# A change to a kernel

A Trainium2 kernel in raw Bass. Each change is traced through the code before it is run; then its result is given, and at the end why.

## The inputs

From the reference program:

~~~python
D_MODEL = 1024
BATCH = 1
SEQ = 1024
DEPTH = 2
N_MIXERS = 2
EPS = 1e-6
A_HEADS = 16
A_KV_HEADS = 4
A_HEAD_DIM = D_MODEL // A_HEADS
A_WIDTH = A_HEADS * A_HEAD_DIM
A_KV_WIDTH = A_KV_HEADS * A_HEAD_DIM
WINDOW = 128
BLOCK = WINDOW
A_IN = 2 * A_WIDTH + 2 * A_KV_WIDTH
B_HEADS = 8
B_HEAD_K = 128
B_HEAD_V = 128
B_KW = B_HEADS * B_HEAD_K
B_VW = B_HEADS * B_HEAD_V
CONV_WIDTH = 5
CHUNK = 64
B_IN = 2 * B_KW + 2 * B_VW + 4 * B_HEADS
kernel_name = "hybrid_swa_sink_alibi_gated_deltanet_bidir"
_drawn_inputs = setup_inputs
def setup_inputs(seed: int = 0) -> dict:
    key = jax.random.key(seed)
    ks = jax.random.split(key, 16)
    f32 = jnp.float32
    nrm = lambda k, shape, scale: jax.random.normal(k, shape, f32) * scale
    dt = jnp.exp(jax.random.uniform(ks[10], (2, B_HEADS), f32, np.log(1e-3), np.log(1e-1)))
    return {
        "x": jax.random.normal(ks[0], (BATCH, SEQ, D_MODEL), f32),
        "attn_norm": 1.0 + nrm(ks[1], (D_MODEL,), 0.02),
        "attn_w_in": nrm(ks[2], (D_MODEL, A_IN), D_MODEL ** -0.5),
        "attn_sink": nrm(ks[3], (A_HEADS,), 0.5),
        "attn_w_out": nrm(ks[4], (A_WIDTH, D_MODEL), A_WIDTH ** -0.5),
        "delta_norm": 1.0 + nrm(ks[5], (D_MODEL,), 0.02),
        "delta_w_in": nrm(ks[6], (D_MODEL, B_IN), D_MODEL ** -0.5),
        "delta_conv": nrm(ks[7], (CONV_WIDTH, 2 * B_KW + B_VW), CONV_WIDTH ** -0.5),
        "delta_a_log": jnp.log(jax.random.uniform(ks[8], (2, B_HEADS), f32, 1.0, 16.0)),
        "delta_dt_bias": dt + jnp.log(-jnp.expm1(-dt)),
        "delta_out_norm": 1.0 + nrm(ks[9], (B_HEAD_V,), 0.02),
        "delta_w_out": nrm(ks[11], (B_VW, D_MODEL), B_VW ** -0.5),
        "final_norm": 1.0 + nrm(ks[12], (D_MODEL,), 0.02),
    }
def setup_inputs(seed=0):
    import zlib
    import numpy as np
    out = dict(_drawn_inputs(seed))
    spreads = {}
    factors = {'attn_norm': 8.0,
     'attn_sink': 5.942,
     'delta_norm': 23.98,
     'delta_out_norm': 40.32,
     'final_norm': 8.338}
    for name, (base, spread) in spreads.items():
        noise = np.random.default_rng([zlib.crc32(name.encode()), seed]).standard_normal(out[name].shape)
        drawn = base * np.exp(spread * noise) if base else spread * noise
        out[name] = __import__('jax').numpy.asarray(drawn.astype(out[name].dtype))
    for name, factor in factors.items():
        out[name] = (out[name] * factor).astype(out[name].dtype)
    return out
~~~

## The kernel

This version passes the check below. Parts that the changes do not touch are left out, as marked.

~~~python
import concourse.bass as bass
from concourse import mybir
from contextlib import ExitStack
F32 = mybir.dt.float32
F32R = mybir.dt.float32r
I32 = mybir.dt.int32
ALU = mybir.AluOpType
ACT = mybir.ActivationFunctionType
AX = mybir.AxisListType
P = 128
SEQ, D = 1024, 1024
NT = SEQ // P
KT = D // P
HALF = 512
EPS = 1e-6
NEG = -1e30
A_HEADS, A_GROUPS, DH = 16, 4, 64
HPG = A_HEADS // A_GROUPS
W0_TILES = 5
B_HEADS = 8
W1_TILES = 4
FIN_EARLY = 10
FIN_HEADS = 6
BLK = 16
LV0 = 4
XR = 3
def hybrid_encoder_kernel(nc, x, w0, wout0, w1, wba, wout1, norm0, norm1, normf, sink, convw, alog, dtb, onorm, out):
    ctx = ExitStack()
    with ctx:
        def sb(name, shape, dt=F32):
            return ctx.enter_context(nc.sbuf_tensor(name, shape, dt))
        def sem(name):
            return ctx.enter_context(nc.semaphore(name))
# ... lines 34 to 37 left out
        stat = sb("stat", [P, 6, NT])
# ... lines 39 to 43 left out
        ARENA = 52096
        arena_at = nc.sbuf_base
        arena = sb("arena", [P, ARENA])
        top = [0]
        def take(shape):
            n = 1
            for s in shape:
                n *= s
            a = arena[:, top[0]:top[0] + n]
            top[0] += n
            assert top[0] <= ARENA, top[0]
            names = "abcdef"[:len(shape)]
            if len(shape) == 1:
                return a
            return a.rearrange(f"p ({' '.join(names)}) -> p {' '.join(names)}",
                               **{c: s for c, s in zip(names[:-1], shape[:-1])})
        def take_rounded(name, shape):
            t = nc.alloc_sbuf_tensor_at(name, [P] + shape, F32R, offset=arena_at + 4 * top[0])
            take(shape)
            return t
        hn_hi = take_rounded("hn_hi", [KT, SEQ])
        hn_lo = take_rounded("hn_lo", [KT, SEQ])
        HN_END = top[0]
        w0_hi = take_rounded("w0_hi", [2, KT, P])
        w0_lo = take_rounded("w0_lo", [2, KT, P])
        ring0 = take([2, KT, P])
        gate_a = take([2, SEQ])
        top[0] = HN_END
        wout = take([KT, D])
        WOUT_END = top[0]
        kz_b = take([SEQ])
        vtok_b = take([NT, DH])
        gate_b = take([2, SEQ])
        bias = take([HPG, 3 * P])
        pr_at = top[0]
        pr = take([2 * HPG, 3 * P])
        pT = take([3, HALF])
        wba_s = pT[:, 0, 0:KT * 32].rearrange("p (k e) -> p k e", e=32)
        oT = take([KT, SEQ])
        kz_a, kvT = oT[:, KT - 2], oT[:, KT - 1]
        xr = take([XR, D])
        qT = take([2, 2, SEQ])
        xn_of = (qT[:, 1], qT[:, 0])
# ... lines 87 to 90 left out
        sinkb = take([A_HEADS])
        distm = take([3 * P])
        disti = pr[:, 0, :].bitcast(I32)
        spare_at = top[0]
        spare = take([3 * 4 * P])
        vtok_a = spare[:, 0:NT * DH].rearrange("p (c m) -> p c m", c=NT)
        kz, vtok, gateT0 = (kz_a, kz_b), (vtok_a, vtok_b), (gate_a, gate_b)
        hn_half0 = nc.alloc_sbuf_tensor_at("hn_half", [P, 4, 4, P], F32, offset=arena_at + 4 * (pr_at + 2 * 3 * P))
        hn_half1 = nc.alloc_sbuf_tensor_at("hn_half1", [P, 3, 4, P], F32, offset=arena_at + 4 * spare_at)
        assert 2 * 3 * P + 4 * HALF <= 2 * HPG * 3 * P
        def hn_half(q):
            return hn_half0[:, q % 4] if q < 2 * NT else hn_half1[:, q % 3]
        top[0] = HN_END
        q_c = take([SEQ])
        k_c = take([2, SEQ])
# ... lines 106 to 120 left out
        ET = take([2, NT, P])
        wn_at = top[0]
        wn = take([2, NT, P])
        S = take([2, P])
        O1 = take([NT, P])
        baT = O1.rearrange("p c k -> p (c k)")[0:32, :]
        R = take([2, P])
# ... lines 128 to 149 left out
        top[0] = 0
        wout_e = take([KT, D])
        oT_e = take([KT, SEQ])
        top[0] = L1_REST
        gfb = take([D])
        x1r = take([2, D])
        top[0] = HN_END
        ytile = take([2, D])
        ysq = take([D])
        top[0] = WOUT_END
        early_sum = take([FIN_EARLY, HALF])
        assert top[0] <= L1_REST
        bank = [ctx.enter_context(nc.psum_tensor(f"bank{i}", [P, HALF], F32)) for i in range(8)]
        x1_d = nc.dram_tensor("x1_scratch", [P, NT, D], F32).ap()
        oT_d = nc.dram_tensor("oT_scratch", [B_HEADS, P, SEQ], F32).ap()
        gc_d = nc.dram_tensor("gc_scratch", [B_HEADS, 16 * P], F32).ap()
        ld_x = [sem(f"ld_x{t}") for t in range(NT)]
# ... lines 167 to 169 left out
        w0_rounded = sem("w0_rounded")
        w0_split = sem("w0_split")
# ... lines 172 to 175 left out
        hi_done = sem("hi_done")
        st_o = sem("st_o")
        ld_oT = sem("ld_oT")
        ld_fin = [sem(f"ld_fin{i}") for i in range(FIN_HEADS // 2)]
        part_full = sem("part_full")
        part_done = sem("part_done")
        ld_wout = [sem(f"ld_wout0_{i}") for i in range(3)]
        silu0_done = sem("silu0_done")
        ld_wout1 = sem("ld_wout1")
        ld_gf = sem("ld_gf")
        ld_gc = sem("ld_gc")
        ld_x1 = [sem("ld_x1a"), sem("ld_x1b")]
        st_x1 = sem("st_x1")
# ... lines 189 to 194 left out
        xn_done = sem("xn_done")
        xT_done = sem("xT_done")
        hn_done = sem("hn_done")
        acc_full = sem("acc_full")
# ... lines 199 to 208 left out
        o_done = sem("o_done")
        op_full = sem("op_full")
        x1_half = sem("x1_half")
# ... lines 212 to 275 left out
        def above_zero(value):
            return not isinstance(value, int) or value > 0
        def bc(ap, n, axis=1):
            v = ap.unsqueeze(axis)
            shape = list(v.shape)
            shape[axis] = n
            return v.to_broadcast(shape)
        def key_tiles(n):
            return [k for k in (n - 1, n, n + 1) if 0 <= k < NT]
        def tiles_before(n):
            return sum(len(key_tiles(m)) for m in range(n))
        PT_PER_GROUP = tiles_before(NT)
        def layer0_order():
            ev = []
            put = lambda *es: ev.extend(es)
            def use(g, i, hf):
                items = [[("proj", g, i, hf, k)] for k in range(KT)]
                items[-1].append(("evict", g, i, hf))
                tile = g * W0_TILES + i + 2
                if hf == 1 and tile < A_GROUPS * W0_TILES:
                    items[-1] += [("rnd", tile), ("split", tile)]
                return items
            def vt(g, i):
                return [[("vt", g, i), ("vtc", g, i)]]
            stream = []
            def fill(n):
                for _ in range(min(n, len(stream))):
                    put(*stream.pop(0))
# ... lines 304 to 325 left out
            def group_stream(g):
                items = use(g, 3, 1) + use(g, 4, 1)
                if g < A_GROUPS - 1:
                    nxt = use(g + 1, 0, 0) + use(g + 1, 0, 1) + vt(g + 1, 0) + vt(g + 1, 1)
                    nxt += use(g + 1, 1, 0) + use(g + 1, 1, 1) + use(g + 1, 2, 0) + use(g + 1, 2, 1)
                    nxt[KT + 2].append(("kz", g + 1, 0))
                    nxt[2 * KT + 4].append(("kz", g + 1, 1))
                    items += nxt + use(g + 1, 3, 0) + use(g + 1, 4, 0)
                return items
            def op_items(t):
                orders = [(hf, j) for hf in range(2) for j in (4, 5, 6, 7, 0, 1, 2, 3)]
                if t == 0:
                    orders = [(hf, j) for j0 in (4, 0) for hf in range(2) for j in range(j0, j0 + 4)]
                items = [[("op", t, hf, j)] for hf, j in orders]
                seen = [0, 0]
                for it, (hf, j) in zip(items, orders):
                    seen[hf] += 1
                    if seen[hf] == KT:
                        it.append(("add", t, hf))
                items[-1].append(("sq", 1, t))
                if t >= 1:
                    items[4].append(("nrm", 1, t - 1))
                    items[8] += [("ntr", 1, t - 1, 0), ("nout", 1, t - 1, 0), ("nhi", 1, t - 1, 0), ("nlo", 1, t - 1, 0)]
                    items[11] += [("ntr", 1, t - 1, 1), ("nout", 1, t - 1, 1), ("nhi", 1, t - 1, 1), ("nlo", 1, t - 1, 1)]
                return items
            STEPS = A_GROUPS * NT
            put(("bias", 0), ("log", 0, 0), ("mask", 0, 0))
            for B in range(STEPS + 1):
                g, n = B // NT, B % NT
# ... lines 355 to 359 left out
                    quota, share = 8, (1, 1, 1, 1, 2)
                else:
                    quota, share = 16, (2, 2, 2, 2, 3)
                if 2 <= B - (A_GROUPS - 1) * NT < NT + 1:
                    stream += op_items(B - (A_GROUPS - 1) * NT - 2)
                before = len(stream)
                if B < STEPS:
                    put(("log", B, 1), ("mask", B, 1), ("neg", B))
# ... lines 368 to 372 left out
                        fill(share[1 + i])
                if B < STEPS:
                    put(("exp", B))
                    if n == 0:
                        put(("silu0", g, 0))
                    if n == 2:
                        put(("silu0", g, 1))
# ... lines 380 to 388 left out
                fill(quota - (before - len(stream)))
                if n == NT - 1 and g < A_GROUPS - 1:
                    assert not stream, (B, len(stream))
            stream += op_items(NT - 1)
            fill(len(stream) - 8)
            put(("w1rnd", 0), ("w1split", 0), ("w1rnd", 1), ("w1split", 1))
            fill(len(stream))
# ... lines 396 to 398 left out
            for hf in range(2):
                put(("nhi", 1, NT - 1, hf), ("nlo", 1, NT - 1, hf))
            return ev
        AEV = layer0_order()
        def rank_of(keys):
            return {k: r for r, k in enumerate(keys)}
        ACC = rank_of([e for e in AEV if e[0] == "vt" or (e[0] == "proj" and e[4] == 0)])
        TR = rank_of([e[1:] for e in AEV if e[0] == "tr"])
        OP = rank_of([e[1:3] for e in AEV if e[0] == "add"])
        LAST_PROJ = [e[1:] for e in AEV if e[0] == "evict"][-1]
        SILU0 = rank_of([e[1:] for e in AEV if e[0] == "silu0"])
        KZ = rank_of([e[1:] for e in AEV if e[0] == "kz"])
        def acc_rank(g, i, hf):
            return ACC["proj", g, i, hf, 0]
        def acc_emptied(r):
            return acc_free[r % 2], r // 2 + 1
        def s_bank(hd):
            return bank[2 + hd % 2]
        def pT_bank(r):
            return bank[4 + r % 2]
        def ntr_bank(layer, t, hf):
            if layer == 0:
                return bank[4 + 2 * (t % 2) + hf]
            return bank[4] if t == NT - 1 and hf == 1 else bank[7]
        TILES = [("K", 0), ("Q", 0), ("V", 0), ("K", 1), ("V", 1)]
# ... lines 424 to 427 left out
        NTILES = len(TILES)
        FIN_TILES = [5, 0, 1, 2, 6, 3, 4, 7]
# ... lines 430 to 432 left out
            def f(n):
                for e in stream[:n]:
                    ev.append(e)
                    if e[2:] == (1, KT - 1) and e[1] + 2 < NTILES:
                        ev.append(("ws", e[1] + 2))
                del stream[:n]
# ... lines 439 to 442 left out
            def fe(n):
                for items in early[:n]:
                    ev.extend(items)
                del early[:n]
            def put(*events):
                ev.extend(events)
            def conv(part, h, *taps):
                if h < B_HEADS:
                    ev.extend(("conv", part, h, j) for j in taps)
            def stage(what, h):
                ev.extend((what, h, rnd, p) for rnd in range(2) for p in range(2))
            def sub_pieces(h):
                return ([("sub", h, "t"), ("sub", h, "m", 0), ("sub", h, "m", 1), ("sub", h, "m", 2), ("sub", h, "m", 3)]
                        + [("sub", h, "j", j) for j in range(BLK - 1)] + [("sub", h, "r", n) for n in range(4)] + [("sub", h, "o")])
            def spread(h):
                return [("init", h, rnd, p) for rnd in range(2) for p in range(2)]
# ... lines 459 to 562 left out
        EV = layer1_order()
        def by_dve(t):
            return t % 4 == 0 and t >= 8
        def gate_of(h):
            return k_c[:, 0] if h == B_HEADS - 1 else gateT1
        def w_key(e):
            return e[:3] + (0,) if e[0] == "proj" else e
        W_BANK, W_USE, W_DONE = {}, {}, {}
# ... lines 571 to 583 left out
        def w_bank(e):
            return bank[W_BANK[w_key(e)]]
        def evicted(e):
            return W_free[W_BANK[w_key(e)]], W_USE[w_key(e)]
        conv_rank = {e[1:3]: n + 1 for n, e in enumerate([e for e in EV if e[0] == "conv" and e[3] == 4])}
        silu_rank = {e[1:3]: n + 1 for n, e in enumerate([e for e in EV if e[0] == "silu"])}
        def raw_of(part, h):
            return raw_first if (part, h) == ("K", 1) else raw[:, 1 if part == "Q" else 0]
        def raw_reader(part, h):
            return {"K": ("V", h - 1 if h > 1 else -1), "Q": ("Q", h - 1), "V": ("K", h) if h != 1 else ("V", 0)}[part]
        def conv_dst(part, h):
            return {"K": k_c[:, h % 2], "Q": q_c, "V": v_c}[part]
        def fin_bank(u):
            return bank[(2, 3, 4, 5, 0, 1)[u % 6]]
        def tri_bank(rnd, p):
            return bank[2 + 2 * rnd + p]
        def tri64(b):
            return b.rearrange("p (f c i) -> p f c i", f=2, c=4)
        def unit_group(rnd, p):
            d = p
            lo = 4 * rnd if d == 0 else 4 * (1 - rnd)
            return d, lo
        def first_o1(s):
            return s <= 3 or s == NT - 1
        def o1_act(s):
            return sum(2 for i in range(1, s + 1) if first_o1(i))
        def o1_dve(s):
            return sum(2 for i in range(1, s + 1) if not first_o1(i))
        O1_ACT, O1_DVE = o1_act(NT - 1), o1_dve(NT - 1)
        def by4(b):
            return b.rearrange("p (c k) -> p c k", k=P)
        block = ctx.enter_context(nc.Block())
        @block.sync
        def _(sp):
# ... lines 618 to 623 left out
            for t in range(XR, NT):
# ... lines 625 to 634 left out
                if t == XR + 1:
                    for i in range(2):
                        sp.wait_ge(w0_split, i + 1)
                        sp.dma_start(ring0[:, i], w0[0, 2 + i]).then_inc(ld_w[i], 16)
            for tile in range(4, A_GROUPS * W0_TILES):
                sp.wait_ge(w0_split, tile - 1)
                sp.dma_start(ring0[:, tile % 2], w0[tile // W0_TILES, tile % W0_TILES]).then_inc(ld_w[tile % 2], 16)
            sp.wait_ge(xn_done, NT)
            for t in range(XR):
                sp.dma_start(xr[:, t, :], x[:, t, :]).then_inc(ld_x[t], 16)
            sp.wait_ge(w0_split, A_GROUPS * W0_TILES)
            sp.dma_start(wout[:, 4:6], wout0[:, 4:6]).then_inc(ld_wout[0], 16)
            sp.wait_ge(o_done, (A_GROUPS - 1) * NT)
            sp.dma_start(wout[:, 6:8], wout0[:, 6:8]).then_inc(ld_wout[1], 16)
            sp.wait_ge(acc_full, acc_rank(*LAST_PROJ) + 1)
            sp.dma_start(wout[:, 0:4], wout0[:, 0:4]).then_inc(ld_wout[2], 16)
            for t in range(NT):
                if t == NT - 2:
                    for i in range(2):
                        sp.wait_ge(pv_full, A_GROUPS * NT)
                        sp.wait_ge(o_done, A_GROUPS * NT)
                        sp.dma_start(ring1[:, i], w1[0, i]).then_inc(ld_v[i], 16)
                sp.wait_ge(x1_half, 2 * t + 2)
                sp.dma_start(x1_d[:, t, :], xr[:, t % XR, :]).then_inc(st_x1, 16)
                if t + XR < NT:
                    sp.wait_ge(st_x1, 16 * (t + 1))
                    sp.wait_ge(xn_done, NT + t + 1)
                    sp.dma_start(xr[:, t % XR, :], x[:, t + XR, :]).then_inc(ld_x[t + XR], 16)
            for i in range(2):
                sp.wait_ge(w_split, i + 1)
                part, h = TILES[i + 2]
# ... lines 666 to 719 left out
        def _(pool):
# ... lines 721 to 726 left out
            gp.affine_select(out=bandm, in_=bandm, compare_op=ALU.is_ge, fill=NEG, base=0,
                             pattern=[[1, 3 * P]], channel_multiplier=-1).then_inc(pch, 1)
            pool.wait_ge(pch, 3)
            gp.affine_select(out=bandm, in_=bandm, compare_op=ALU.is_ge, fill=NEG, base=2 * P,
                             pattern=[[-1, 3 * P]], channel_multiplier=1).then_inc(consts, 1)
            gp.iota(disti, pattern=[[1, 3 * P]], base=-P, channel_multiplier=-1).then_inc(consts, 1)
            pool.wait_ge(consts, 3)
            for e in AEV:
                if e[0] == "nlo":
                    layer, t, hf = e[1:]
                    q = 2 * (NT * layer + t) + hf
                    tok, ks = slice(t * P, (t + 1) * P), slice(4 * hf, 4 * hf + 4)
                    pool.wait_ge(hi_done, q + 1)
                    gp.tensor_tensor(hn_lo[:, ks, tok], hn_half(q), hn_hi[:, ks, tok].bitcast(F32),
                                     ALU.subtract).then_inc(hn_done, 1)
                elif e[0] == "split":
                    tile = e[1]
                    pool.wait_ge(w0_rounded, tile + 1)
                    gp.tensor_tensor(w0_lo[:, tile % 2], ring0[:, tile % 2], w0_hi[:, tile % 2].bitcast(F32),
                                     ALU.subtract).then_inc(w0_split, 1)
                elif e[0] == "w1split":
                    i = e[1]
                    pool.wait_ge(w_rounded, i + 1)
                    gp.tensor_tensor(w_lo[:, i], ring1[:, i], w_hi[:, i].bitcast(F32), ALU.subtract).then_inc(w_split, 1)
            pool.wait_ge(l1_ready, 1)
            pool.wait_ge(hn_done, 4 * NT)
            for d in range(2):
                gp.memset(emask[:, d], 0.0).then_inc(pch, 1)
                gp.memset(cum[:, d], 1.0).then_inc(pch, 1)
            for j in range(2):
                gp.memset(raw[:, j, 0:2], 0.0)
                gp.memset(raw[:, j, SEQ + 2:SEQ + 4], 0.0).then_inc(consts, 1)
            gp.memset(raw_first[:, 0:2], 0.0)
            gp.memset(raw_first[:, SEQ + 2:SEQ + 4], 0.0).then_inc(consts, 1)
# ... lines 761 to 792 left out
        def _(act):
            sc = nc.scalar
            for e in AEV:
                if e[0] == "sq":
                    layer, t = e[1:]
                    n = NT * layer + t
                    if layer == 0:
                        act.wait_ge(ld_x[t], 16)
                    else:
                        act.wait_ge(x1_half, 2 * t + 2)
                    if above_zero(2 * (n - 1)):
                        act.wait_ge(xT_done, 2 * (n - 1))
                    sc.activation(xn_of[layer][:, t % 2], xr[:, t % XR], ACT.Square,
                                  accum_out=stat[:, 0, t:t + 1]).then_inc(sq_done, 1)
                    act.wait_ge(ms_done, n + 1)
                    sc.activation(stat[:, 2, t:t + 1], stat[:, 1, t:t + 1], ACT.Sqrt).then_inc(rt_done, 1)
                elif e[0] == "nhi":
                    layer, t, hf = e[1:]
                    q = 2 * (NT * layer + t) + hf
                    act.wait_ge(half_done, q + 1)
                    sc.activation(hn_hi[:, 4 * hf:4 * hf + 4, t * P:(t + 1) * P], hn_half(q), ACT.Copy).then_inc(hi_done, 1)
                elif e[0] == "rnd":
                    tile = e[1]
                    act.wait_ge(ld_w[tile % 2], 16 * (tile // 2 + 1))
                    if tile >= 2:
                        act.wait_ge(acc_full, acc_rank((tile - 2) // W0_TILES, (tile - 2) % W0_TILES, 1) + 1)
                    sc.activation(w0_hi[:, tile % 2], ring0[:, tile % 2], ACT.Copy).then_inc(w0_rounded, 1)
                elif e[0] == "evict":
                    g, i, hf = e[1:]
                    r = acc_rank(g, i, hf)
                    sl = slice(hf * HALF, (hf + 1) * HALF)
                    act.wait_ge(acc_full, r + 1)
                    if i == 0:
                        if g > 0:
# ... lines 827 to 841 left out
                elif e[0] == "exp":
                    B = e[1]
# ... lines 844 to 874 left out
            def full(e):
                act.wait_ge(W_full, W_DONE[w_key(e)])
                return w_bank(e), W_free[W_BANK[w_key(e)]]
# ... lines 878 to 1008 left out
        def _(dve):
            ve = nc.vector
            links = [0]
            def link(ins):
                links[0] += 1
                ins.then_inc(dch, 1)
                dve.wait_ge(dch, links[0])
            for h in range(A_HEADS):
                ve.memset(slopes[:, h:h + 1], -float(2.0 ** (-8.0 * (h + 1) / A_HEADS)))
            for e in AEV:
                if e[0] == "nrm":
                    layer, t = e[1:]
                    n = NT * layer + t
                    dve.wait_ge(sq_done, n + 1)
                    ve.tensor_scalar(stat[:, 1, t:t + 1], stat[:, 0, t:t + 1], 1.0 / D, EPS, ALU.mult, ALU.add).then_inc(ms_done, 1)
                    dve.wait_ge(rt_done, n + 1)
                    link(ve.reciprocal(stat[:, 2, t:t + 1], stat[:, 2, t:t + 1]))
                    ve.tensor_scalar(xn_of[layer][:, t % 2], xr[:, t % XR], stat[:, 2, t:t + 1], None, ALU.mult).then_inc(xn_done, 1)
                elif e[0] == "nout":
                    layer, t, hf = e[1:]
                    q = 2 * (NT * layer + t) + hf
                    if q == 0:
                        dve.wait_ge(ld_g0, 16)
                    dve.wait_ge(xT_done, q + 1)
                    back = 4 if layer == 0 else 3
                    if q >= back:
                        dve.wait_ge(hn_done, q - back + 1)
                    ve.tensor_tensor(hn_half(q), ntr_bank(layer, t, hf).rearrange("p (k i) -> p k i", i=P),
                                     bc((g0, g1)[layer][:, 4 * hf:4 * hf + 4], P, 2), ALU.mult).then_inc(half_done, 1)
                elif e[0] == "dist":
                    dve.wait_ge(ld_small, 16 * 7)
# ... lines 1040 to 1080 left out
                elif e[0] == "neg":
                    B = e[1]
# ... lines 1083 to 1085 left out
                elif e[0] == "norm":
                    B = e[1]
# ... lines 1088 to 1095 left out
                elif e[0] == "gate":
                    B = e[1]
                    g, m = B // NT, B % NT
                    dve.wait_ge(pv_full, B + 1)
                    if m % 4 == 0:
                        dve.wait_ge(silu0_done, SILU0[g, m // 4] + 1)
                    ve.tensor_tensor(oT[:, 2 * g:2 * g + 2, m * P:(m + 1) * P], bank[6][:, 0:2 * P].rearrange("p (j q) -> p j q", j=2),
                                     gateT0[g % 2][:, :, m * P:(m + 1) * P], ALU.mult).then_inc(o_done, 1)
                elif e[0] == "add":
                    t, hf = e[1:]
                    u = 2 * t + hf
                    sl = slice(hf * HALF, (hf + 1) * HALF)
                    dve.wait_ge(op_full, u + 1)
                    dve.wait_ge(ld_x[t], 32)
                    ve.tensor_tensor(xr[:, t % XR, sl], bank[u % 2][:], xr[:, t % XR, sl], ALU.add).then_inc(x1_half, 1)
            dve.wait_ge(hn_done, 4 * NT)
            dve.wait_ge(st_x1, 16 * NT)
            ve.memset(rq2, 0.0).then_inc(l1_ready, 1)
            iv, jv = vpp[:, 0].bitcast(I32), vpp[:, 1].bitcast(I32)
            def level_rows(d):
                link(ve.tensor_tensor(vpp[:, 6 + d], vpp[:, 4], cum[:, 1 - d], ALU.mult))
                for rows in quads:
                    link(ve.scalar_tensor_tensor(lev4[rows, d], vpp[rows, 6 + d, rows], -1.0, ident[rows, rows],
                                                 ALU.mult, ALU.subtract))
                    for rnd in range(2):
                        link(ve.tensor_copy(inE[rows, rnd, d], bc(ident[rows, rows], 4)))
# ... lines 1122 to 1144 left out
            def by_chunk(ap):
                return ap.rearrange("p (c e) -> p c e", e=16)
# ... lines 1147 to 1165 left out
            def full(e):
                dve.wait_ge(W_full, W_DONE[w_key(e)])
                return w_bank(e), W_free[W_BANK[w_key(e)]]
            def gram_rows(e, bank_of, part):
                h, g, cc = e[1:]
                c = 4 * g + cc
                for d in range(2):
                    u = 8 * d + c
                    ins = ve.scalar_tensor_tensor(wq[:, d, c, part], bank_of[:, cc * P:(cc + 1) * P], head_tab2[:, h % 2, 7, u:u + 1],
                                                  ET[:, d, c], ALU.mult, ALU.mult)
                return ins
# ... lines 1177 to 1312 left out
                    def turned(ap):
                        return ap.rearrange("p a b -> p b a")
# ... lines 1315 to 1387 left out
        def _(pe):
            te = nc.tensor
            def gate_logits(hf):
                pe.wait_ge(hn_done, 2 * NT + NT * (hf + 1))
                for k in range(KT):
                    for m, (wp, hp) in enumerate(((wba_hi, hn_hi), (wba_hi, hn_lo), (wba_lo, hn_hi))):
                        ins = te.matmul(bank[2 + hf][0:32, :], wp[:, k], hp[:, k, hf * HALF:(hf + 1) * HALF],
                                        start=(k == 0 and m == 0), stop=(k == KT - 1 and m == 2))
                ins.then_inc(ba_full, 1)
            pe.wait_ge(consts, 3)
            for e in AEV:
# ... lines 1399 to 1462 left out
                elif e[0] == "pv":
                    B = e[1]
# ... lines 1465 to 1477 left out
                                            start=(i == 0), stop=(i == len(kt) - 1))
                    ins.then_inc(pv_full, 1)
                elif e[0] == "op":
                    t, hf, j = e[1:]
                    u = 2 * t + hf
                    b = bank[u % 2]
                    if j == 4:
                        if u < 2:
                            pe.wait_ge(*acc_emptied(len(ACC) - 2 + u))
                        else:
                            pe.wait_ge(x1_half, u - 1)
                    if u == 0 and j in (0, 4, 6):
                        pe.wait_ge(ld_wout[{4: 0, 6: 1, 0: 2}[j]], 16)
                    if j == 6:
                        pe.wait_ge(o_done, (A_GROUPS - 1) * NT + t + 1)
                    ins = te.matmul(b[:], oT[:, j, t * P:(t + 1) * P], wout[:, j, hf * HALF:(hf + 1) * HALF],
                                    start=(j == 4), stop=(j == 3))
                    if j == 3:
                        ins.then_inc(op_full, 1)
                elif e[0] == "gl":
                    gate_logits(e[1])
            def work(e):
                sem_free, uses = evicted(e)
                if uses > 1:
                    pe.wait_ge(sem_free, uses - 1)
                return w_bank(e)
# ... lines 1504 to 1726 left out
def kernel(**inputs):
# ... lines 1728 to 1731 left out
    def tiles(w, starts):
        w3 = w.reshape(KT, P, -1)
        return np.stack([np.concatenate([w3[:, :, a:b] for a, b in cols], axis=2).transpose(1, 0, 2) for cols in starts])
    AW, KW = A_HEADS * DH, A_GROUPS * DH
# ... lines 1736 to 1740 left out
    BW = B_HEADS * P
# ... lines 1742 to 1762 left out
    for name, a in arrays.items():
        sent["in_" + name] = np.ascontiguousarray(a)
        args.append(nc.dram_tensor("in_" + name, a.shape, F32, kind="ExternalInput").ap())
    args.append(nc.dram_tensor("out", (SEQ, D), F32, kind="ExternalOutput").ap())
# ... lines 1767 to 1770 left out
~~~

## The check

Each version is built for the chip and then run in the instruction-level simulator with its race detector on. The run must end, and the outputs must be finite and agree with the reference within bounds. A version can fail by a data race, a semaphore race, a deadlock, NaN or inf, wrong values, a read of memory that it has not written, or a refusal by the build. The simulator fills memory that was never written with NaN and refuses most reads of bytes that still belong to an earlier tile. The race detector takes semaphore waits and drains, with what follows from them, as order. Queue order serves between TensorE's matmuls and transposes, except in the row-tile case below; on another engine it does not order a compute instruction's write after an earlier compute instruction's read, whatever the distance. It also counts as data races, when nothing orders them, two engines on one PSUM bank and 32-partition quadrant, reads included; two matmuls from different row tiles of one tiling mode into one bank and quadrant; and two Pool instructions in which different Q7 cores both read or both write the same 16 partitions, the cores being counted from each operand's start partition. A wait on an engine's compute instruction covers its earlier compute instructions. Most reads of SBUF or PSUM bytes last written under another tensor's name are refused, padding included.

## Change 1, to the kernel above

~~~diff
--- before.py
+++ after.py
@@ -64,21 +64,27 @@
         hn_hi = take_rounded("hn_hi", [KT, SEQ])
         hn_lo = take_rounded("hn_lo", [KT, SEQ])
         HN_END = top[0]
+        hn_f = nc.alloc_sbuf_tensor_at("hn_plain", [P, KT, SEQ], F32, offset=arena_at + 4 * KT * SEQ)
         w0_hi = take_rounded("w0_hi", [2, KT, P])
         w0_lo = take_rounded("w0_lo", [2, KT, P])
+        ring_at = top[0]
         ring0 = take([2, KT, P])
         gate_a = take([2, SEQ])
-        top[0] = HN_END
-        wout = take([KT, D])
         WOUT_END = top[0]
+        assert WOUT_END == HN_END + KT * D
+        wout_late = nc.alloc_sbuf_tensor_at("wout_late", [P, 4, D], F32, offset=arena_at + 4 * ring_at)
+        wout_late_lo = nc.alloc_sbuf_tensor_at("wout_late_lo", [P, 4, D], F32R, offset=arena_at + 4 * ring_at)
         kz_b = take([SEQ])
         vtok_b = take([NT, DH])
         gate_b = take([2, SEQ])
         bias = take([HPG, 3 * P])
-        pr_at = top[0]
         pr = take([2 * HPG, 3 * P])
         pT = take([3, HALF])
         wba_s = pT[:, 0, 0:KT * 32].rearrange("p (k e) -> p k e", e=32)
+        oT_plain = [nc.alloc_sbuf_tensor_at(f"oT_plain{i}", [P, 4, SEQ], F32, offset=arena_at + 4 * (top[0] + i * 4 * SEQ))
+                    for i in range(2)]
+        oT_lo = [nc.alloc_sbuf_tensor_at(f"oT_lo{i}", [P, 4, SEQ], F32R, offset=arena_at + 4 * (top[0] + i * 4 * SEQ))
+                 for i in range(2)]
         oT = take([KT, SEQ])
         kz_a, kvT = oT[:, KT - 2], oT[:, KT - 1]
         xr = take([XR, D])
@@ -91,15 +97,12 @@
         sinkb = take([A_HEADS])
         distm = take([3 * P])
         disti = pr[:, 0, :].bitcast(I32)
-        spare_at = top[0]
+        oT_hi = nc.alloc_sbuf_tensor_at("oT_hi", [P, 3, 4, P], F32R, offset=arena_at + 4 * top[0])
         spare = take([3 * 4 * P])
         vtok_a = spare[:, 0:NT * DH].rearrange("p (c m) -> p c m", c=NT)
         kz, vtok, gateT0 = (kz_a, kz_b), (vtok_a, vtok_b), (gate_a, gate_b)
-        hn_half0 = nc.alloc_sbuf_tensor_at("hn_half", [P, 4, 4, P], F32, offset=arena_at + 4 * (pr_at + 2 * 3 * P))
-        hn_half1 = nc.alloc_sbuf_tensor_at("hn_half1", [P, 3, 4, P], F32, offset=arena_at + 4 * spare_at)
-        assert 2 * 3 * P + 4 * HALF <= 2 * HPG * 3 * P
-        def hn_half(q):
-            return hn_half0[:, q % 4] if q < 2 * NT else hn_half1[:, q % 3]
+        def hn_part(t, hf):
+            return hn_f[:, 4 * hf:4 * hf + 4, t * P:(t + 1) * P]
         top[0] = HN_END
         q_c = take([SEQ])
         k_c = take([2, SEQ])
@@ -179,7 +182,9 @@
         ld_fin = [sem(f"ld_fin{i}") for i in range(FIN_HEADS // 2)]
         part_full = sem("part_full")
         part_done = sem("part_done")
-        ld_wout = [sem(f"ld_wout0_{i}") for i in range(3)]
+        ld_wout = [sem(f"ld_wout0_{i}") for i in range(4)]
+        oT_rounded = sem("oT_rounded")
+        oT_split = sem("oT_split")
         silu0_done = sem("silu0_done")
         ld_wout1 = sem("ld_wout1")
         ld_gf = sem("ld_gf")
@@ -332,22 +337,28 @@
                     nxt[2 * KT + 4].append(("kz", g + 1, 1))
                     items += nxt + use(g + 1, 3, 0) + use(g + 1, 4, 0)
                 return items
-            def op_items(t):
-                orders = [(hf, j) for hf in range(2) for j in (4, 5, 6, 7, 0, 1, 2, 3)]
-                if t == 0:
-                    orders = [(hf, j) for j0 in (4, 0) for hf in range(2) for j in range(j0, j0 + 4)]
-                items = [[("op", t, hf, j)] for hf, j in orders]
-                seen = [0, 0]
-                for it, (hf, j) in zip(items, orders):
-                    seen[hf] += 1
-                    if seen[hf] == KT:
-                        it.append(("add", t, hf))
-                items[-1].append(("sq", 1, t))
-                if t >= 1:
-                    items[4].append(("nrm", 1, t - 1))
-                    items[8] += [("ntr", 1, t - 1, 0), ("nout", 1, t - 1, 0), ("nhi", 1, t - 1, 0), ("nlo", 1, t - 1, 0)]
-                    items[11] += [("ntr", 1, t - 1, 1), ("nout", 1, t - 1, 1), ("nhi", 1, t - 1, 1), ("nlo", 1, t - 1, 1)]
+            def op_items(part, t):
+                items = [[("op", part, t, hf, j)] for hf in range(2) for j in range(4 * part, 4 * part + 4)]
+                for hf in range(2):
+                    items[4 * hf + 3].append(("add", part, t, hf))
+                if part == 0:
+                    after = OP_SEQ.index((0, t)) + 2
+                    if after < NT:
+                        items[-1] += [("ornd", after), ("osplit", after)]
+                else:
+                    items[-1].append(("sq", 1, t))
+                    if t >= 1:
+                        items[3].append(("nrm", 1, t - 1))
+                        items[5] += [("ntr", 1, t - 1, 0), ("nout", 1, t - 1, 0), ("nhi", 1, t - 1, 0), ("nlo", 1, t - 1, 0)]
+                        items[7] += [("ntr", 1, t - 1, 1), ("nout", 1, t - 1, 1), ("nhi", 1, t - 1, 1), ("nlo", 1, t - 1, 1)]
                 return items
+            def late_op(t):
+                split = [("ornd", NT + t), ("osplit", NT + t)]
+                if stream:
+                    stream[max(0, len(stream) - 8)] += split
+                else:
+                    put(*split)
+                stream.extend(op_items(1, t))
             STEPS = A_GROUPS * NT
             put(("bias", 0), ("log", 0, 0), ("mask", 0, 0))
             for B in range(STEPS + 1):
@@ -360,8 +371,14 @@
                     quota, share = 8, (1, 1, 1, 1, 2)
                 else:
                     quota, share = 16, (2, 2, 2, 2, 3)
-                if 2 <= B - (A_GROUPS - 1) * NT < NT + 1:
-                    stream += op_items(B - (A_GROUPS - 1) * NT - 2)
+                late = B - (A_GROUPS - 1) * NT
+                if late == 1:
+                    put(*[(what, i) for i in range(2) for what in ("ornd", "osplit")])
+                if late == 2:
+                    for part, t in OP_SEQ[:NT]:
+                        stream.extend(op_items(part, t))
+                if 2 <= late < NT + 1:
+                    late_op(late - 2)
                 before = len(stream)
                 if B < STEPS:
                     put(("log", B, 1), ("mask", B, 1), ("neg", B))
@@ -373,6 +390,9 @@
                         fill(share[1 + i])
                 if B < STEPS:
                     put(("exp", B))
+                    if late in (0, 1, 3, 4):
+                        for j in {0: (0, 1), 1: (2, 3), 3: (4, 5), 4: (6, 7)}[late]:
+                            put(("wornd", j), ("wosplit", j))
                     if n == 0:
                         put(("silu0", g, 0))
                     if n == 2:
@@ -389,7 +409,7 @@
                 fill(quota - (before - len(stream)))
                 if n == NT - 1 and g < A_GROUPS - 1:
                     assert not stream, (B, len(stream))
-            stream += op_items(NT - 1)
+            late_op(NT - 1)
             fill(len(stream) - 8)
             put(("w1rnd", 0), ("w1split", 0), ("w1rnd", 1), ("w1split", 1))
             fill(len(stream))
@@ -399,12 +419,35 @@
             for hf in range(2):
                 put(("nhi", 1, NT - 1, hf), ("nlo", 1, NT - 1, hf))
             return ev
+        OP_SEQ = [(0, t) for t in (3, 4, 5, 6, 7, 0, 1, 2)] + [(1, t) for t in range(NT)]
+        def xr_of(layer, t):
+            if layer == 0:
+                return xr[:, t % XR]
+            return xr[:, (OP_SEQ.index((0, t)) if t < XR else NT + t - XR) % XR]
+        def xr_early(t):
+            return xr[:, OP_SEQ.index((0, t)) % XR]
+        def wout_rows(j, hf):
+            if j < 4:
+                return hn_hi[:, 2 * j + hf, 0:HALF], hn_lo[:, 2 * j + hf, 0:HALF]
+            hi = (w0_hi, w0_lo)[(j - 4) // 2][:, j % 2].rearrange("p k i -> p (k i)")
+            return hi[:, hf * HALF:(hf + 1) * HALF], wout_late_lo[:, j - 4, hf * HALF:(hf + 1) * HALF]
+        def wout_loaded(j):
+            if j < 4:
+                return hn_f[:, 2 * j:2 * j + 2, 0:HALF]
+            return wout_late[:, j - 4].rearrange("p (f n) -> p f n", f=2)
+        def wout_hi(j):
+            if j < 4:
+                return hn_hi[:, 2 * j:2 * j + 2, 0:HALF]
+            return (w0_hi, w0_lo)[(j - 4) // 2][:, j % 2].rearrange("p (f k) i -> p f (k i)", f=2)
+        def wout_lo(j):
+            if j < 4:
+                return hn_lo[:, 2 * j:2 * j + 2, 0:HALF]
+            return wout_late_lo[:, j - 4].rearrange("p (f n) -> p f n", f=2)
         AEV = layer0_order()
         def rank_of(keys):
             return {k: r for r, k in enumerate(keys)}
         ACC = rank_of([e for e in AEV if e[0] == "vt" or (e[0] == "proj" and e[4] == 0)])
         TR = rank_of([e[1:] for e in AEV if e[0] == "tr"])
-        OP = rank_of([e[1:3] for e in AEV if e[0] == "add"])
         LAST_PROJ = [e[1:] for e in AEV if e[0] == "evict"][-1]
         SILU0 = rank_of([e[1:] for e in AEV if e[0] == "silu0"])
         KZ = rank_of([e[1:] for e in AEV if e[0] == "kz"])
@@ -640,26 +683,35 @@
                 sp.wait_ge(w0_split, tile - 1)
                 sp.dma_start(ring0[:, tile % 2], w0[tile // W0_TILES, tile % W0_TILES]).then_inc(ld_w[tile % 2], 16)
             sp.wait_ge(xn_done, NT)
-            for t in range(XR):
-                sp.dma_start(xr[:, t, :], x[:, t, :]).then_inc(ld_x[t], 16)
+            for part, t in OP_SEQ[:XR]:
+                sp.dma_start(xr_early(t), x[:, t, :]).then_inc(ld_x[t], 16)
+            sp.wait_ge(acc_full, acc_rank(A_GROUPS - 1, W0_TILES - 1, 0) + 1)
+            for i in range(2):
+                sp.dma_start(hn_f[:, 4 * i:4 * i + 4, 0:HALF],
+                             wout0[:, 2 * i:2 * i + 2].rearrange("p j (f n) -> p (j f) n", f=2)).then_inc(ld_wout[i], 16)
             sp.wait_ge(w0_split, A_GROUPS * W0_TILES)
-            sp.dma_start(wout[:, 4:6], wout0[:, 4:6]).then_inc(ld_wout[0], 16)
             sp.wait_ge(o_done, (A_GROUPS - 1) * NT)
-            sp.dma_start(wout[:, 6:8], wout0[:, 6:8]).then_inc(ld_wout[1], 16)
-            sp.wait_ge(acc_full, acc_rank(*LAST_PROJ) + 1)
-            sp.dma_start(wout[:, 0:4], wout0[:, 0:4]).then_inc(ld_wout[2], 16)
+            for i in range(2, 4):
+                sp.dma_start(wout_late[:, 2 * i - 4:2 * i - 2], wout0[:, 2 * i:2 * i + 2]).then_inc(ld_wout[i], 16)
+            for i in range(NT - XR):
+                t = OP_SEQ[i][1]
+                sp.wait_ge(x1_half, 2 * i + 2)
+                sp.dma_start(x1_d[:, t, :], xr_early(t)).then_inc(st_x1, 16)
+                sp.wait_ge(st_x1, 16 * (i + 1))
+                nxt = OP_SEQ[i + XR][1]
+                sp.dma_start(xr_early(nxt), x[:, nxt, :]).then_inc(ld_x[nxt], 16)
             for t in range(NT):
                 if t == NT - 2:
                     for i in range(2):
                         sp.wait_ge(pv_full, A_GROUPS * NT)
                         sp.wait_ge(o_done, A_GROUPS * NT)
                         sp.dma_start(ring1[:, i], w1[0, i]).then_inc(ld_v[i], 16)
-                sp.wait_ge(x1_half, 2 * t + 2)
-                sp.dma_start(x1_d[:, t, :], xr[:, t % XR, :]).then_inc(st_x1, 16)
+                sp.wait_ge(x1_half, 2 * (NT + t) + 2)
+                sp.dma_start(x1_d[:, t, :], xr_of(1, t)).then_inc(st_x1, 16)
                 if t + XR < NT:
-                    sp.wait_ge(st_x1, 16 * (t + 1))
+                    sp.wait_ge(st_x1, 16 * (NT - XR + t + 1))
                     sp.wait_ge(xn_done, NT + t + 1)
-                    sp.dma_start(xr[:, t % XR, :], x[:, t + XR, :]).then_inc(ld_x[t + XR], 16)
+                    sp.dma_start(xr_of(1, t + XR), x1_d[:, t + XR, :]).then_inc(ld_x[t + XR], 16)
             for i in range(2):
                 sp.wait_ge(w_split, i + 1)
                 part, h = TILES[i + 2]
@@ -737,13 +789,24 @@
                     q = 2 * (NT * layer + t) + hf
                     tok, ks = slice(t * P, (t + 1) * P), slice(4 * hf, 4 * hf + 4)
                     pool.wait_ge(hi_done, q + 1)
-                    gp.tensor_tensor(hn_lo[:, ks, tok], hn_half(q), hn_hi[:, ks, tok].bitcast(F32),
+                    gp.tensor_tensor(hn_lo[:, ks, tok], hn_part(t, hf), hn_hi[:, ks, tok].bitcast(F32),
                                      ALU.subtract).then_inc(hn_done, 1)
                 elif e[0] == "split":
                     tile = e[1]
                     pool.wait_ge(w0_rounded, tile + 1)
                     gp.tensor_tensor(w0_lo[:, tile % 2], ring0[:, tile % 2], w0_hi[:, tile % 2].bitcast(F32),
                                      ALU.subtract).then_inc(w0_split, 1)
+                elif e[0] == "wosplit":
+                    j = e[1]
+                    pool.wait_ge(w0_rounded, A_GROUPS * W0_TILES + j + 1)
+                    gp.tensor_tensor(wout_lo(j), wout_loaded(j), wout_hi(j).bitcast(F32), ALU.subtract).then_inc(w0_split, 1)
+                elif e[0] == "osplit":
+                    i = e[1]
+                    part, t = OP_SEQ[i]
+                    tok = slice(t * P, (t + 1) * P)
+                    pool.wait_ge(oT_rounded, i + 1)
+                    gp.tensor_tensor(oT_lo[part][:, :, tok], oT_plain[part][:, :, tok], oT_hi[:, i % 3].bitcast(F32),
+                                     ALU.subtract).then_inc(oT_split, 1)
                 elif e[0] == "w1split":
                     i = e[1]
                     pool.wait_ge(w_rounded, i + 1)
@@ -799,18 +862,34 @@
                     if layer == 0:
                         act.wait_ge(ld_x[t], 16)
                     else:
-                        act.wait_ge(x1_half, 2 * t + 2)
+                        act.wait_ge(x1_half, 2 * (NT + t) + 2)
                     if above_zero(2 * (n - 1)):
                         act.wait_ge(xT_done, 2 * (n - 1))
-                    sc.activation(xn_of[layer][:, t % 2], xr[:, t % XR], ACT.Square,
+                    sc.activation(xn_of[layer][:, t % 2], xr_of(layer, t), ACT.Square,
                                   accum_out=stat[:, 0, t:t + 1]).then_inc(sq_done, 1)
+                elif e[0] == "nrm":
+                    layer, t = e[1:]
+                    n = NT * layer + t
                     act.wait_ge(ms_done, n + 1)
                     sc.activation(stat[:, 2, t:t + 1], stat[:, 1, t:t + 1], ACT.Sqrt).then_inc(rt_done, 1)
                 elif e[0] == "nhi":
                     layer, t, hf = e[1:]
                     q = 2 * (NT * layer + t) + hf
                     act.wait_ge(half_done, q + 1)
-                    sc.activation(hn_hi[:, 4 * hf:4 * hf + 4, t * P:(t + 1) * P], hn_half(q), ACT.Copy).then_inc(hi_done, 1)
+                    sc.activation(hn_hi[:, 4 * hf:4 * hf + 4, t * P:(t + 1) * P], hn_part(t, hf), ACT.Copy).then_inc(hi_done, 1)
+                elif e[0] == "wornd":
+                    j = e[1]
+                    act.wait_ge(ld_wout[j // 2], 16)
+                    if j >= 4:
+                        act.wait_ge(acc_full, acc_rank(*LAST_PROJ) + 1)
+                    sc.activation(wout_hi(j), wout_loaded(j), ACT.Copy).then_inc(w0_rounded, 1)
+                elif e[0] == "ornd":
+                    i = e[1]
+                    part, t = OP_SEQ[i]
+                    act.wait_ge(o_done, (A_GROUPS - 1) * NT + (t + 1 if part else 0))
+                    if i >= 3:
+                        act.wait_ge(op_full, 2 * (i - 3) + 2)
+                    sc.activation(oT_hi[:, i % 3], oT_plain[part][:, :, t * P:(t + 1) * P], ACT.Copy).then_inc(oT_rounded, 1)
                 elif e[0] == "rnd":
                     tile = e[1]
                     act.wait_ge(ld_w[tile % 2], 16 * (tile // 2 + 1))
@@ -1023,17 +1102,14 @@
                     ve.tensor_scalar(stat[:, 1, t:t + 1], stat[:, 0, t:t + 1], 1.0 / D, EPS, ALU.mult, ALU.add).then_inc(ms_done, 1)
                     dve.wait_ge(rt_done, n + 1)
                     link(ve.reciprocal(stat[:, 2, t:t + 1], stat[:, 2, t:t + 1]))
-                    ve.tensor_scalar(xn_of[layer][:, t % 2], xr[:, t % XR], stat[:, 2, t:t + 1], None, ALU.mult).then_inc(xn_done, 1)
+                    ve.tensor_scalar(xn_of[layer][:, t % 2], xr_of(layer, t), stat[:, 2, t:t + 1], None, ALU.mult).then_inc(xn_done, 1)
                 elif e[0] == "nout":
                     layer, t, hf = e[1:]
                     q = 2 * (NT * layer + t) + hf
                     if q == 0:
                         dve.wait_ge(ld_g0, 16)
                     dve.wait_ge(xT_done, q + 1)
-                    back = 4 if layer == 0 else 3
-                    if q >= back:
-                        dve.wait_ge(hn_done, q - back + 1)
-                    ve.tensor_tensor(hn_half(q), ntr_bank(layer, t, hf).rearrange("p (k i) -> p k i", i=P),
+                    ve.tensor_tensor(hn_part(t, hf), ntr_bank(layer, t, hf).rearrange("p (k i) -> p k i", i=P),
                                      bc((g0, g1)[layer][:, 4 * hf:4 * hf + 4], P, 2), ALU.mult).then_inc(half_done, 1)
                 elif e[0] == "dist":
                     dve.wait_ge(ld_small, 16 * 7)
@@ -1099,17 +1175,18 @@
                     dve.wait_ge(pv_full, B + 1)
                     if m % 4 == 0:
                         dve.wait_ge(silu0_done, SILU0[g, m // 4] + 1)
-                    ve.tensor_tensor(oT[:, 2 * g:2 * g + 2, m * P:(m + 1) * P], bank[6][:, 0:2 * P].rearrange("p (j q) -> p j q", j=2),
+                    ve.tensor_tensor(oT_plain[g // 2][:, 2 * (g % 2):2 * (g % 2) + 2, m * P:(m + 1) * P], bank[6][:, 0:2 * P].rearrange("p (j q) -> p j q", j=2),
                                      gateT0[g % 2][:, :, m * P:(m + 1) * P], ALU.mult).then_inc(o_done, 1)
                 elif e[0] == "add":
-                    t, hf = e[1:]
-                    u = 2 * t + hf
+                    part, t, hf = e[1:]
+                    u = 2 * OP_SEQ.index((part, t)) + hf
                     sl = slice(hf * HALF, (hf + 1) * HALF)
+                    row = (xr_of(1, t) if part else xr_early(t))[:, sl]
                     dve.wait_ge(op_full, u + 1)
-                    dve.wait_ge(ld_x[t], 32)
-                    ve.tensor_tensor(xr[:, t % XR, sl], bank[u % 2][:], xr[:, t % XR, sl], ALU.add).then_inc(x1_half, 1)
+                    dve.wait_ge(ld_x[t], 48 if part and t >= XR else 32)
+                    ve.tensor_tensor(row, bank[u % 2][:], row, ALU.add).then_inc(x1_half, 1)
             dve.wait_ge(hn_done, 4 * NT)
-            dve.wait_ge(st_x1, 16 * NT)
+            dve.wait_ge(st_x1, 16 * (2 * NT - XR))
             ve.memset(rq2, 0.0).then_inc(l1_ready, 1)
             iv, jv = vpp[:, 0].bitcast(I32), vpp[:, 1].bitcast(I32)
             def level_rows(d):
@@ -1478,21 +1555,24 @@
                                             start=(i == 0), stop=(i == len(kt) - 1))
                     ins.then_inc(pv_full, 1)
                 elif e[0] == "op":
-                    t, hf, j = e[1:]
-                    u = 2 * t + hf
-                    b = bank[u % 2]
-                    if j == 4:
+                    part, t, hf, j = e[1:]
+                    i = OP_SEQ.index((part, t))
+                    u = 2 * i + hf
+                    if j == 4 * part:
                         if u < 2:
                             pe.wait_ge(*acc_emptied(len(ACC) - 2 + u))
                         else:
                             pe.wait_ge(x1_half, u - 1)
-                    if u == 0 and j in (0, 4, 6):
-                        pe.wait_ge(ld_wout[{4: 0, 6: 1, 0: 2}[j]], 16)
-                    if j == 6:
-                        pe.wait_ge(o_done, (A_GROUPS - 1) * NT + t + 1)
-                    ins = te.matmul(b[:], oT[:, j, t * P:(t + 1) * P], wout[:, j, hf * HALF:(hf + 1) * HALF],
-                                    start=(j == 4), stop=(j == 3))
-                    if j == 3:
+                        if hf == 0:
+                            pe.wait_ge(oT_split, i + 1)
+                    if hf == 0 and i in (0, NT):
+                        pe.wait_ge(w0_split, A_GROUPS * W0_TILES + j + 1)
+                    o_lo = oT_lo[part][:, j - 4 * part, t * P:(t + 1) * P]
+                    o_hi = oT_hi[:, i % 3, j - 4 * part]
+                    w_rows_hi, w_rows_lo = wout_rows(j, hf)
+                    for m, (op, wp) in enumerate(((o_hi, w_rows_hi), (o_lo, w_rows_hi), (o_hi, w_rows_lo))):
+                        ins = te.matmul(bank[u % 2][:], op, wp, start=(j == 4 * part and m == 0), stop=(j == 4 * part + 3 and m == 2))
+                    if j == 4 * part + 3:
                         ins.then_inc(op_full, 1)
                 elif e[0] == "gl":
                     gate_logits(e[1])
~~~

### Trace

1. Hunks in order.
 - Layout: `hn_f` (F32) lies at word 8192, the bytes of `hn_lo`. `wout` goes; `wout_late` and `wout_late_lo` lie on `ring0` plus `gate_a`; `oT_plain`/`oT_lo` lie on `oT`; `oT_hi` lies on `spare`; `hn_half` becomes `hn_part`.
 - Semaphores: `ld_wout` grows to 4; `oT_rounded` and `oT_split` are new.
 - Event order: `op` splits into part 0 (rows 0-3) and part 1 (rows 4-7). `late_op`, `ornd`, `osplit`, `wornd` and `wosplit` are new.
 - Helpers: `OP_SEQ`, `xr_of`, `xr_early` and the `wout_*` functions.
 - SP: new output-weight loads, five early x1 stores, and reloads from `x1_d`.
 - Pool and ACT: rounding and subtracting events; Sqrt moves from `sq` to `nrm`.
 - DVE: `nout` loses its `hn_done` wait; `add` and the final `st_x1` count change.
 - PE: three F32R matmuls per row block.

2. Space. `HN_END` is 16384. `w0_hi`, `w0_lo`, `ring0` and `gate_a` take 2048 words each, so `WOUT_END` is 24576 and the assert holds. `wout_late` needs 4096 words, exactly `ring0` plus `gate_a`. `oT_hi` needs 3*4*128 = 1536, exactly `spare`. The arena does not grow.

3. In-place `hn_f`. `nout` writes `hn_part`, ACT reads it after `half_done`, and Pool reads it after `hi_done` and writes `hn_lo` over the same elements. Each read uses the name of the last write. In layer 0 every slice is written once, so the dropped `hn_done` wait protected only the old ring.

4. Does loading output weights into `hn_f[:, :, 0:512]` destroy live activations? SP waits for `acc_rank(A_GROUPS - 1, W0_TILES - 1, 0) + 1`, the last half-0 projection. The remaining `use(3,3,1)` and `use(3,4,1)` read columns 512-1023. ACT overwrites `hn_hi` only after `ld_wout`, hence after that same wait. Closed.

5. Does layer 1 overwrite those weights too early? `nout` for (1,0) comes in `op_items(1, 1)`, after all part-0 matmuls in PE order. DVE waits for `xT_done`, which covers PE's earlier matmuls. The Trainium skill (TensorE: Matmul & The Clock Gate) says matmuls complete in program order. That wait closes it, and `nhi` follows through `half_done`.

6. Late rows. SP waits for `w0_split` 20 and `o_done` 24. Splits 18 and 19 have then finished with `ring0`, and the group-2 gates with `gate_a`; group 3 uses `gate_b`. `wornd` 4-7 overwrite `w0_hi` and `w0_lo` after `LAST_PROJ`; 4 and 5 go to `w0_hi`, 6 and 7 to `w0_lo`. Their low parts overwrite `wout_late` in place under `wout_late_lo`, the name PE reads.

7. Counts on `w0_rounded` and `w0_split`. Tile 19 is attached to `use(3,2,1)`, and the assert empties the stream before B=24. `wornd` 0 therefore makes count 21, matching `A_GROUPS * W0_TILES + j + 1`. PE waits for 21..24 at i=0 and 25..28 at i=8. The last splits are emitted at late 4. Part 1 follows 64 part-0 items that start at late 2, so even 16 per step puts it after late 4.

8. `oT` ring. Entries 0 and 1 are issued at late 1 and entry 2 after index 0. Entry 3 uses slot 0 and waits for `op_full` 2, the end of index 0. Entry 8 is inserted at the first item of index 7 and waits for 12, the end of index 5. Entry 15 waits for 26, the end of index 12, and sits no earlier than the run of index 14. Pool's reads of a slot are covered because PE waited for `oT_split` first. `vtok_a` under the ring was last read by pv 23, covered by `o_done` 24.

9. Are all rows ready when rounded? Part 1 of t waits for `o_done` 24+t+1. Gates write `oT_plain`, ACT and Pool read `oT_plain`, and PE reads `oT_lo`. Names match. Exact placement of the gate events is in the omitted part of layer0_order.

10. `xr` slots. Early order 3,4,5,6,7,0,1,2 gives slots 0,1,2,0,1,2,0,1. SP stores the first five and refills the same slot each time after `st_x1`. Rows 0,1,2 remain in slots 2,0,1, as `xr_of(1, t)` says. Row 3 uses slot (8+3-3)%3 = 2, row 5 slot 1, row 7 slot 0. Stored row t+3 is read back after its store has been waited for.

11. Load and store values. Rows 3-7 receive three loads, wait 48; rows 0-2 receive two, wait 32. Stores total 5+8 = 13, matching `2 * NT - XR`. At layer-1 t=0 the reload waits for `st_x1` 96, six stores. The second load follows `xn_done` 8, and the third follows the early add, so increments do not overlap a lower wait.

12. Could DVE's part-1 add of row 0 read its own part-0 result unordered? Part 0 uses u=10,11; part 1 uses u=16. PE waits for `x1_half` 15 before that group, and DVE waits for `op_full` 17. The round trip closes it. Row 2 (u=14,15 against u=20) has a wait of 19.

13. PSUM. Groups use `bank[u % 2]`; starts occur at j=0 or 4 with m=0, stops at j=3 or 7 with m=2. For u>=2 the `x1_half` wait of u-1 frees the bank. The first two still wait for `acc_emptied`. No two open groups share a bank.

14. Sqrt under `nrm`. ACT now blocks at a new place. In layer 1, `sq(1,t)` needs transposes through t-2, while `nrm(1,t-1)` is already at item 3, so no cycle appears. Layer 0's event order is left out in layer0_order; no printed line shows a reversal.

15. Operands. Pool touches only SBUF; the F32R operands are written by ACT Copy or Pool subtract; moving width is 512. The weight DMA rearrangement merges j and f because D = 2*512. In the tail, `w1rnd` is before op(1,7), while SP's `ring1` load needs only adds through row 5, plus earlier conditions. No cycle there.

16. Weighing. No printed line leads to a fault. The riskiest new access is layer 1's write through `hn_f` over weights 0-3; `dve.wait_ge(xT_done, q + 1)` closes it behind the part-0 matmuls. Left-over risk lies in unseen event order. The forecast is a pass.

Verdict before the run: it passes the check (chance of passing: 80 in 100).

### Result

The version passed the check. It also gave the right result on a Trainium2 chip.

## Why change 1 passed

A near version read memory that it had not written, or went out of bounds:

~~~text
RuntimeError: Attempt to read data for sbuf tensor oT_plain_57 (id: 25) accessed memory that's potentially conflicting with
  - arena (line 31, 
~~~

From that version to this one (the hunks that bear on the fault; one other is left out):

~~~diff
--- before.py
+++ after.py
@@ -82,6 +82,8 @@
         pT = take([3, HALF])
         wba_s = pT[:, 0, 0:KT * 32].rearrange("p (k e) -> p k e", e=32)
-        oT_lo = nc.alloc_sbuf_tensor_at("oT_lo", [P, KT, SEQ], F32R, offset=arena_at + 4 * top[0])
-        oT_plain = nc.alloc_sbuf_tensor_at("oT_plain", [P, KT, SEQ], F32, offset=arena_at + 4 * top[0])
+        oT_plain = [nc.alloc_sbuf_tensor_at(f"oT_plain{i}", [P, 4, SEQ], F32, offset=arena_at + 4 * (top[0] + i * 4 * SEQ))
+                    for i in range(2)]
+        oT_lo = [nc.alloc_sbuf_tensor_at(f"oT_lo{i}", [P, 4, SEQ], F32R, offset=arena_at + 4 * (top[0] + i * 4 * SEQ))
+                 for i in range(2)]
         oT = take([KT, SEQ])
         kz_a, kvT = oT[:, KT - 2], oT[:, KT - 1]
@@ -802,7 +804,7 @@
                     i = e[1]
                     part, t = OP_SEQ[i]
-                    js, tok = slice(4 * part, 4 * part + 4), slice(t * P, (t + 1) * P)
+                    tok = slice(t * P, (t + 1) * P)
                     pool.wait_ge(oT_rounded, i + 1)
-                    gp.tensor_tensor(oT_lo[:, js, tok], oT_plain[:, js, tok], oT_hi[:, i % 3].bitcast(F32),
+                    gp.tensor_tensor(oT_lo[part][:, :, tok], oT_plain[part][:, :, tok], oT_hi[:, i % 3].bitcast(F32),
                                      ALU.subtract).then_inc(oT_split, 1)
                 elif e[0] == "w1split":
@@ -888,5 +890,5 @@
                     if i >= 3:
                         act.wait_ge(op_full, 2 * (i - 3) + 2)
-                    sc.activation(oT_hi[:, i % 3], oT[:, 4 * part:4 * part + 4, t * P:(t + 1) * P], ACT.Copy).then_inc(oT_rounded, 1)
+                    sc.activation(oT_hi[:, i % 3], oT_plain[part][:, :, t * P:(t + 1) * P], ACT.Copy).then_inc(oT_rounded, 1)
                 elif e[0] == "rnd":
                     tile = e[1]
@@ -1174,5 +1176,5 @@
                     if m % 4 == 0:
                         dve.wait_ge(silu0_done, SILU0[g, m // 4] + 1)
-                    ve.tensor_tensor(oT[:, 2 * g:2 * g + 2, m * P:(m + 1) * P], bank[6][:, 0:2 * P].rearrange("p (j q) -> p j q", j=2),
+                    ve.tensor_tensor(oT_plain[g // 2][:, 2 * (g % 2):2 * (g % 2) + 2, m * P:(m + 1) * P], bank[6][:, 0:2 * P].rearrange("p (j q) -> p j q", j=2),
                                      gateT0[g % 2][:, :, m * P:(m + 1) * P], ALU.mult).then_inc(o_done, 1)
                 elif e[0] == "add":
~~~

The most fragile place is the name under which the gated attention output is stored. `oT_plain` and `oT_lo` lie on the bytes of the arena view `oT`. For entry i, Pool reads `oT_plain[part]` and writes the remainder as `oT_lo[part]`.

The check's rule decides: most reads of bytes last written under another tensor's name are refused. Here the DVE gate writes `ve.tensor_tensor(oT_plain[g // 2][:, 2 * (g % 2):2 * (g % 2) + 2, m * P:(m + 1) * P], ...)`. ACT rounds from `oT_plain[part]`, and Pool reads the same name. Groups 0 and 1 fill the four rows of part 0; groups 2 and 3 fill those of part 1.

In the near version the gate wrote `oT[:, 2 * g:2 * g + 2, ...]`, an arena view. ACT also read `oT`, but Pool read `oT_plain[:, js, tok]`. The message names `oT_plain_57` as the tensor read and `arena` as the conflict. The read is most likely Pool's in `osplit`, because that is the only printed use of `oT_plain` there.

The run does not show whether cutting the aliases into two halves was also needed; renaming only the gate's output and ACT's input was not run.

The trace in hindsight. The forecast was right. Step 9 decides it: "Gates write `oT_plain`, ACT and Pool read `oT_plain`, and PE reads `oT_lo`. Names match."



Recounted: ring waits 2, 12 and 26; reload wait 96; 13 stores; `w0_split` 21 to 28; `x1_half` 15 and 19.

Step 16 ranks the write through `hn_f` as riskiest, while the near run broke at the name that step 9 closes. Steps 9 and 14 rest partly on the left-out event order, and step 7 on the left-out condition for the quota. The passing run settles those doubts for the simulator, and the correct chip result supports them there.

To carry over. When a change adds aliases of one buffer for in-place rounding and subtraction, list for each read the name under which its bytes were last written, including by an engine whose line could have kept the old view.
